# A change to a kernel

A Trainium2 kernel in raw Bass. Each change is traced through the code before it is run; then its result is given, and at the end why.

## The inputs

From the reference program:

~~~python
D_MODEL = 1024
BATCH = 1
SEQ = 128
DEPTH = 1
DEC_BATCH = 1
DEC_SEQ = 512
PAST_LEN = 256
GRID_W = 64
GLA_HEADS = 4
GLA_DK = 64
GLA_DV = 128
GLA_QK = GLA_HEADS * GLA_DK
GLA_V = GLA_HEADS * GLA_DV
GLA_LOWRANK = 16
GLA_GATE_NORM = 16.0
GLA_CHUNK = 64
NA_HEADS = 8
NA_HD = 64
NA_W = NA_HEADS * NA_HD
NA_WIN_ROWS = 8
NA_WIN_COLS = 16
D_FF = 2816
CONV_W = 3
EPS = 1e-6
Q_BLOCK = 128
IN_SIZES = (GLA_QK, GLA_QK, GLA_V, GLA_V, GLA_LOWRANK, GLA_LOWRANK, NA_W, NA_W, NA_W, D_MODEL, D_MODEL)
D_IN = sum(IN_SIZES)
kernel_name = 'hybrid_gla_natten_prefix_dit_step'
_drawn_inputs = setup_inputs
def setup_inputs(seed: int = 0) -> dict:
    key = jax.random.key(seed)
    ks = jax.random.split(key, 28)
    nrm = lambda kk, shape, s=1.0: jax.random.normal(kk, shape, jnp.float32) * s
    gain = lambda kk, shape: 1.0 + 0.02 * jax.random.normal(kk, shape, jnp.float32)
    L = DEPTH
    return {
        'x_prompt': nrm(ks[0], (BATCH, SEQ, D_MODEL)),
        'x_sample': nrm(ks[1], (DEC_BATCH, DEC_SEQ, D_MODEL)),
        'c': nrm(ks[2], (DEC_BATCH, D_MODEL)),
        'cache_na_k': nrm(ks[3], (DEC_BATCH, L, PAST_LEN, NA_HEADS, NA_HD)),
        'cache_na_v': nrm(ks[4], (DEC_BATCH, L, PAST_LEN, NA_HEADS, NA_HD)),
        'state_gla_fwd': nrm(ks[5], (DEC_BATCH, L, GLA_HEADS, GLA_DK, GLA_DV), 2.0),
        'state_gla_bwd': nrm(ks[6], (DEC_BATCH, L, GLA_HEADS, GLA_DK, GLA_DV), 2.0),
        'c_ctx': nrm(ks[7], (D_MODEL,)),
        'w_ada': nrm(ks[8], (L, D_MODEL, 6 * D_MODEL), 0.3 * D_MODEL ** -0.5),
        'b_ada': nrm(ks[9], (L, 6 * D_MODEL), 0.02),
        'g_norm_mix': gain(ks[10], (L, D_MODEL)),
        'w_in': nrm(ks[11], (L, D_MODEL, D_IN), D_MODEL ** -0.5),
        'w_alpha_fwd': nrm(ks[12], (L, GLA_LOWRANK, GLA_QK), GLA_LOWRANK ** -0.5),
        'b_alpha_fwd': nrm(ks[13], (L, GLA_QK), 0.1),
        'w_alpha_bwd': nrm(ks[14], (L, GLA_LOWRANK, GLA_QK), GLA_LOWRANK ** -0.5),
        'b_alpha_bwd': nrm(ks[15], (L, GLA_QK), 0.1),
        'g_gla_norm': gain(ks[16], (L, GLA_DV)),
        'g_q_norm': gain(ks[17], (L, NA_HD)),
        'g_k_norm': gain(ks[18], (L, NA_HD)),
        'rpb': nrm(ks[19], (L, NA_HEADS, 2 * NA_WIN_ROWS - 1, 2 * NA_WIN_COLS - 1), 0.1),
        'w_gla_o': nrm(ks[20], (L, GLA_V, D_MODEL), GLA_V ** -0.5),
        'w_na_o': nrm(ks[21], (L, NA_W, D_MODEL), NA_W ** -0.5),
        'w_out': nrm(ks[22], (L, D_MODEL, D_MODEL), D_MODEL ** -0.5),
        'g_norm_ffn': gain(ks[23], (L, D_MODEL)),
        'w_up': nrm(ks[24], (L, D_MODEL, 2 * D_FF), D_MODEL ** -0.5),
        'w_conv': nrm(ks[25], (L, CONV_W, 2 * D_FF), CONV_W ** -0.5),
        'b_conv': nrm(ks[26], (L, 2 * D_FF), 0.02),
        'w_down': nrm(ks[27], (L, D_FF, D_MODEL), D_FF ** -0.5),
    }
def setup_inputs(seed=0):
    import zlib
    import numpy as np
    out = dict(_drawn_inputs(seed))
    spreads = {}
    factors = {'cache_na_k': 8.0,
     'cache_na_v': 7.984,
     'state_gla_fwd': 8.0,
     'state_gla_bwd': 8.0,
     'g_gla_norm': 37.787,
     'g_q_norm': 8.0,
     'g_k_norm': 8.049,
     'rpb': 8.0,
     'w_na_o': 2.776,
     'g_norm_ffn': 8.0,
     'b_conv': 8.0}
    for name, (base, spread) in spreads.items():
        noise = np.random.default_rng([zlib.crc32(name.encode()), seed]).standard_normal(out[name].shape)
        drawn = base * np.exp(spread * noise) if base else spread * noise
        out[name] = __import__('jax').numpy.asarray(drawn.astype(out[name].dtype))
    for name, factor in factors.items():
        out[name] = (out[name] * factor).astype(out[name].dtype)
    return out
~~~

## The kernel

This version passes the check below. Parts that the changes do not touch are left out, as marked.

~~~python
from contextlib import ExitStack
import concourse.bass as bass
from concourse import mybir
P = 128
F32 = mybir.dt.float32
F32R = mybir.dt.float32r
U8 = mybir.dt.uint8
I32 = mybir.dt.int32
ACT = mybir.ActivationFunctionType
ALU = mybir.AluOpType
AX = mybir.AxisListType
D = 1024
# ... lines 13 to 25 left out
NF = D_FF // P
# ... lines 27 to 43 left out
N_PLAIN = 2
C_WIN = C_UP + 2 * N_PLAIN
H_DOWN = HX + C_WIN + 7 * (NF - N_PLAIN)
L_DOWN = C_WIN + 6 * (NF - N_PLAIN)
# ... lines 48 to 89 left out
def hybrid_dit_step(nc, x_prompt, x_sample, c, cache_k, cache_v, state_f, state_b, c_ctx, w_ada, b_ada,
# ... lines 91 to 93 left out
    with ExitStack() as ctx:
# ... lines 95 to 99 left out
        ident = at("ident", 0, [P])
# ... lines 101 to 153 left out
        S = at("S", R + 87040, [2, 4, 2, DV])
# ... lines 155 to 278 left out
        PA = ctx.enter_context(nc.psum_tensor("PA", [P, 4 * BANK], F32))
# ... lines 280 to 316 left out
        hi_done, lo_done = sem("hi_done"), sem("lo_done")
# ... lines 318 to 323 left out
        rows_set, mod_ps, mod_set, a1_set = sem("rows_set"), sem("mod_ps"), sem("mod_set"), sem("a1_set")
# ... lines 325 to 371 left out
        def _(sp):
            def chunk(slot, n, src, col, free, k=8, src2=None):
                if free is not None:
                    sp.wait_ge(lo_done, free)
# ... lines 376 to 384 left out
            sp.dma_start(ident[:, :], tables[:, 0:128]).then_inc(tab_in, 16)
# ... lines 386 to 418 left out
            def go_chunk(a):
                slot = (C_GO + a) % 2
                sp.wait_ge(lo_done, C_GO + a - 1)
# ... lines 422 to 441 left out
            sp.wait_ge(lo_done, C_GO + 3)
            m_pair(1, ("A11", "A12"))
            sp.wait_ge(lo_done, C_GO + 4)
# ... lines 445 to 457 left out
            def m_freed(p):
                sp.wait_ge(sum_set, 2 * p + 2)
                sp.wait_ge(lo_done, m_low("A12", p))
# ... lines 461 to 475 left out
            def wide_chunk(g, n, src, after, slot):
                c, q = n // (src.shape[1] // 2), n % (src.shape[1] // 2)
                if after:
                    sp.wait_ge(lo_done, g - 1)
# ... lines 480 to 504 left out
            for n in range(6, 8):
                sp.wait_ge(lo_done, out_at(n - 6))
# ... lines 507 to 519 left out
            for j in range(N_PLAIN, NF):
# ... lines 521 to 523 left out
                elif j == 3:
                    sp.wait_ge(lo_done, C_WIN)
                else:
                    sp.wait_ge(lo_done, C_WIN + LOWS["A12", j - 2])
# ... lines 528 to 532 left out
            sp.wait_ge(lo_done, C_WIN + LOWS["S1", NF - 1])
            sp.dma_start(first_raw[0][:, :], w_dn_v[:, 0, 0:512]).then_inc(aside_in, 16)
            for n in range(1, N_DOWN):
                if n < 3:
                    sp.wait_ge(lo_done, C_WIN + LOWS["A12", NF - 1])
                wide_chunk(L_DOWN + n, n, w_dn_v, n >= 3, n % 2 ^ 1)
# ... lines 539 to 542 left out
        def _(pool):
            def lo(slot, ready, k=8, done=1):
                pool.wait_ge(hi_done, ready)
                pool.tensor_tensor(wlo[:, slot, 0:k, :], wraw[:, slot, 0:k, :],
                                   whi[:, slot, 0:k, :].bitcast(F32), ALU.subtract).then_inc(lo_done, done)
# ... lines 548 to 561 left out
            pool.tensor_tensor(third_lo[:, :, :], wraw[:, 1, :, :], third_hi[:, :, :].bitcast(F32), ALU.subtract).then_inc(lo_done, 1)
# ... lines 563 to 600 left out
            def lo_in_parts(slot, ready):
# ... lines 602 to 605 left out
                ins.then_inc(lo_done, 1)
# ... lines 607 to 623 left out
            def m_unit_low(p, name):
# ... lines 625 to 631 left out
                pool.tensor_tensor(m_lo[name], m_value(p, name), m_hi[name].bitcast(F32), ALU.subtract).then_inc(lo_done, 1)
# ... lines 633 to 658 left out
            for c in range(4):
                pool.wait_ge(hi_done, H_NO + c + 1)
                w_hi, w_lo = no_weights(c)
                raw = m_raw[:, c, :, :] if c < 2 else wraw[:, c % 2 ^ 1, :, :]
                pool.tensor_tensor(w_lo, raw, w_hi.bitcast(F32), ALU.subtract).then_inc(lo_done, 1)
            for i, n in enumerate(OUT_CONVERTED):
                if n < 2:
                    lo((C_OUT + n) % 2, HX + C_OUT + i + 1)
                    continue
                raw = out_raw[:, n - 2, :, :] if n < 2 + N_ASIDE else wraw[:, (C_OUT + n) % 2, :, :]
                pool.wait_ge(hi_done, HX + C_OUT + i + 1)
                pool.tensor_tensor(out_lo[n][:, :].unsqueeze(1), raw.rearrange("p k n -> p (k n)").unsqueeze(1),
                                   out_hi[n][:, :].bitcast(F32).unsqueeze(1), ALU.subtract).then_inc(lo_done, 1)
            lo(1, HX + C_UP + 1)
            lo(0, HX + C_UP + 2)
            def first_tokens(k0):
                span = slice(0, 3 * P)
                for k in range(k0, k0 + 4):
                    ins = pool.tensor_tensor(h2f[:, k, span], h_hi[:, k, span].bitcast(F32), h_lo[:, k, span].bitcast(F32), ALU.add)
                ins.then_inc(pooled_set, 1)
            def pair1_low(slot):
                pool.wait_ge(hi_done, HX + C_UP + 4 - slot)
                pool.tensor_tensor(pair1_lo[:, slot, :, :], wraw[:, slot, :, :], pair1_hi[:, slot, :, :].bitcast(F32), ALU.subtract)\
                    .then_inc(lo_done, 1)
            pool.wait_ge(out_used, 4)
            pair1_low(1)
            pair1_low(0)
            pool.wait_ge(x2_set, 2 * NT)
            pool.wait_ge(h2lo_set, NK)
            pool.wait_ge(x2n_set, NT)
            first_tokens(0)
            first_tokens(4)
            def unit_low(j, name):
                if not N_PLAIN <= j < NF:
                    return
                pool.wait_ge(hi_done, HX + C_WIN + HIGHS[name, j])
                if name == "S1":
                    pool.wait_ge(up_ps, BLOCKS + (2 * N_PLAIN + PRODUCTS["P5", j - 1] if j > N_PLAIN else 2))
                pool.tensor_tensor(unit_lo[name], value_of(j, name), unit_hi[name].bitcast(F32), ALU.subtract).then_inc(lo_done, 1)
            def pooled(j, name, x, y, op):
                if not N_PLAIN <= j < NF:
                    return
                if name == "S1" and j > N_PLAIN:
                    pool.wait_ge(sum_set, SUMS["S2", j - 1])
                else:
                    pool.wait_ge(up_ps, BLOCKS + (2 * N_PLAIN + PRODUCTS["P7", j - 1] if j > N_PLAIN else 2))
                pool.wait_ge(pair_in[j % 2], PAIR_LOADS[j % 2] + 64 * (j // 2))
                pool.tensor_tensor(value_of(j, name), value_of(j, x), value_of(j, y), op).then_inc(pooled_set, 1)
            for c in CYCLES:
                unit_low(c, "A12")
                unit_low(c + 1, "A11")
                pooled(c + 1, "S1", "A21", "A22", ALU.add)
                unit_low(c + 1, "S1")
                pooled(c + 1, "S3", "A11", "A21", ALU.subtract)
                unit_low(c + 1, "S3")
                unit_low(c + 1, "A22")
                unit_low(c + 1, "S4")
            for n in range(N_DOWN):
                if n == 0:
                    pool.wait_ge(hi_done, H_DOWN + 1)
                    for k, n0 in ((0, 0), (0, 256), (1, 0), (1, 256)):
                        ins = pool.tensor_tensor(wide(first_lo)[:, k, n0:n0 + 256], first_raw[k][:, n0:n0 + 256],
                                                 wide(first_hi)[:, k, n0:n0 + 256].bitcast(F32), ALU.subtract)
                    ins.then_inc(lo_done, 1)
                else:
                    lo(n % 2 ^ 1, H_DOWN + n + 1)
        @block.tensor
        def _(pe):
            def project(slot, ready, hi, lo, ps, pair, k0=0, k1=8, w0=0, start=True, stop=True, done=None, by=1, whi=whi, wlo=wlo):
                if ready is not None:
                    pe.wait_ge(lo_done, ready)
                for k in range(k0, k1):
                    for b in range(2):
                        out = ps[:, (2 * pair + b) * BANK:(2 * pair + b) * BANK + HALF]
                        tok = slice(b * HALF, (b + 1) * HALF)
                        pe.matmul(out, whi[:, slot, w0 + k, :], hi(k)[:, tok], start=start and k == k0, stop=False)
                        pe.matmul(out, whi[:, slot, w0 + k, :], lo(k)[:, tok], start=False, stop=False)
                    for b in range(2):
                        out = ps[:, (2 * pair + b) * BANK:(2 * pair + b) * BANK + HALF]
                        tok = slice(b * HALF, (b + 1) * HALF)
                        mm = pe.matmul(out, wlo[:, slot, w0 + k, :], hi(k)[:, tok], start=False, stop=stop and k == k1 - 1)
                if done is not None:
                    mm.then_inc(done, by)
            hh = lambda k: h_hi[:, k, :]
            hl = lambda k: h_lo[:, k, :]
            pe.wait_ge(tab_in, 16)
            pe.wait_ge(cvec_in, 16 * 3)
            pe.transpose(PA[:, 1024:1024 + ROWS_1], vec_rows[0:ROWS_1, 1, :], ident[0:ROWS_1, 0:ROWS_1]).then_inc(vec_ps, 1)
            pe.wait_ge(vec_in, 16 * 12)
            pe.wait_ge(cvec_done, 1)
            for s, n in ((0, ROWS_0), (2, ROWS_2)):
                pe.transpose(PA[:, 1024 + s * P:1024 + s * P + n], vec_rows[0:n, s, :], ident[0:n, 0:n]).then_inc(vec_ps, 1)
            for t in range(NT):
                pe.wait_ge(xn_set, t + 1)
                if t >= 3:
                    pe.wait_ge(xt_cp_act, t - 2)
                for f in range(NK):
                    tr = pe.transpose(x_bank(t)[:, f * P:(f + 1) * P], x_rows[:, t, f * P:(f + 1) * P], ident[:, :])
                tr.then_inc(xt_ps, 1)
            def modulation_rows(g):
                if g:
                    pe.wait_ge(rows_set, g)
                pe.wait_ge(ada_in[g], 32)
                for k in range(NK):
                    for a in range(4):
                        mm = pe.matmul(PA[32 * a:32 * a + 32, 1024:1024 + P], cond32[:, k, :],
                                       ada[g][:, k, a * P:(a + 1) * P], start=k == 0, stop=k == NK - 1)
                mm.then_inc(ada_ps, 1)
            def rows_to_columns(g):
                pe.wait_ge(rows_set, g + 1)
                if g:
                    pe.wait_ge(mod_set, 2 * g)
                pe.matmul(PA[:, 1536 + 8 * g:1536 + 8 * g + 8].rearrange("p (a c) -> p a c", c=2), mod_rows[:, g, :],
                          ident[:, :].rearrange("p (a r) -> p a r", a=4)[:, :, 0:2], start=True, stop=True).then_inc(mod_ps, 1)
            def first_tile(n, k):
                pe.wait_ge(hlo_set, k + 1)
                if k == 0:
                    pe.wait_ge(lo_done, n + 1)
                project(n % 2, None, hh, hl, PJ if n == 1 else PA, n % 2, k0=k, k1=k + 1, start=k == 0, stop=k == NK - 1,
                        done=tile_ready if k == NK - 1 else None, by=3 - n)
            def low_rank(g):
                pe.wait_ge(ht_set, 2 * g + 2)
                if g == 0:
                    pe.wait_ge(raw_in[0], 16)
                for k in (2 * g, 2 * g + 1):
                    for b in range(2):
                        c0 = 32 * (2 * b + k % 2)
                        mm = pe.matmul(PJ[c0:c0 + 32, 0:HALF], w_z[:, k, :], h_t[:, k % 4, b * HALF:(b + 1) * HALF],
                                       start=g == 0, stop=g == ADA_GROUPS - 1)
                mm.then_inc(z_ps, 1)
            pe.wait_ge(cond_done, 3)
            pe.wait_ge(vec_done, 1)
            modulation_rows(0)
            rows_to_columns(0)
            modulation_rows(1)
            pe.wait_ge(xt_cp_act, 3)
            pe.wait_ge(xt_cp_dve, 2)
            for g in range(ADA_GROUPS):
                first_tile(1, 2 * g)
                if g < ADA_GROUPS - 1:
                    rows_to_columns(g + 1)
                first_tile(1, 2 * g + 1)
                low_rank(g)
                if g < ADA_GROUPS - 2:
                    first_tile(2, 2 * g)
                    first_tile(2, 2 * g + 1)
                    modulation_rows(g + 2)
                else:
                    first_tile(2, 2 * g)
                    first_tile(2, 2 * g + 1)
            pe.wait_ge(tile_freed, 1)
            project(0, 4, hh, hl, PJ, 1, done=tile_ready, whi=third_hi[:, :, :].unsqueeze(1), wlo=third_lo[:, :, :].unsqueeze(1))
            pe.wait_ge(tile_freed, 3)
            pe.wait_ge(past_in, 16 * 10)
            for j in range(4):
                for b in range(2):
                    tr = pe.transpose(PA[:, j * PAST + b * P:j * PAST + (b + 1) * P], kc_tok[:, b, j * P:(j + 1) * P], ident[:, :])
            tr.then_inc(kct_ps, 1)
            project(0, 5, hh, hl, PJ, 0, done=tile_ready)
            pe.wait_ge(kct_cp, 1)
            pe.wait_ge(ones_in, 32)
            def gate_pair(d):
                if d:
                    pe.wait_ge(la_abs, 2)
                    pe.wait_ge(la_min, 2)
                for m in range(2):
                    for b in range(2):
                        mm = pe.matmul(PA[:, m * 1024 + b * BANK:m * 1024 + b * BANK + HALF],
                                       w_alpha[64 * b:64 * b + 64, 2 * d + m, :], z[64 * b:64 * b + 64, :], start=True, stop=True)
                    mm.then_inc(la_ps, 1)
            gate_pair(0)
            pe.wait_ge(tile_freed, 4)
            project(1, 6, hh, hl, PJ, 1, done=tile_ready)
            gate_pair(1)
            with pe.Fori(0, 3) as i:
                for b in range(2):
                    pe.wait_ge(tile_freed, i * 2 + (b + 5))
                    project(b, i * 2 + (b + 7), hh, hl, PJ, b, done=tile_ready)
            pe.wait_ge(tile_freed, 11)
            project(0, 13, hh, hl, PJ, 0, done=tile_ready)
            def v_rows():
                pe.wait_ge(tile_freed, 9)
                pe.wait_ge(la_abs, 4)
                pe.wait_ge(la_min, 4)
                for t in range(NT):
                    if t == 4:
                        pe.wait_ge(lv_cp, 1)
                    for f in range(4):
                        tr = pe.transpose(level_bank(t % 4)[:, f * P:(f + 1) * P], U[:, 4 + f, t * P:(t + 1) * P], ident[:, :])
                    tr.then_inc(vt_ps, 1)
            def level(n):
                pe.wait_ge(lv_set, n + 1)
                for g, t0 in enumerate((0, 2, 4)):
                    nt = min(2, NT - t0)
                    pe.wait_ge(lv_cp, NT + 6 * (n - 1) + 2 * g + 2 if n else NT)
                    if n == 0 and g == 2:
                        pe.wait_ge(tile_freed, C_NA + 1)
                    for t in range(t0, t0 + nt):
                        for dt in range(2):
                            for r in range(2):
                                o = ((t - t0) * 2 + dt) * P
                                mm = pe.matmul(level_bank(2 * g + r)[:, o:o + P], level_of(n)[64 * r:64 * r + 64, 2 + dt, t * P:(t + 1) * P],
                                               level_of(n)[64 * r:64 * r + 64, dt, t * P:(t + 1) * P], start=True, stop=True)
                                if t == t0 + nt - 1 and dt == 1:
                                    mm.then_inc(lv_ps, 1)
            def key_rows():
                for d in range(2):
                    pe.wait_ge(lv_set, N_LEVEL + d + 1)
                    for g, t0 in enumerate((0, 2, 4)):
                        j = 3 * d + g
                        if j < 4:
                            pe.wait_ge(lv_cp, NT + 6 * (N_LEVEL - 1) + j + 1)
                        else:
                            pe.wait_ge(tile_freed, C_NA + 10)
                        for t in range(t0, min(t0 + 2, NT)):
                            for dt in range(2):
                                o = ((t - t0) * 2 + dt) * P
                                tr = pe.transpose(key_bank(j)[:, o:o + P], lvl[:, d, 2 + dt, t * P:(t + 1) * P], ident[:, :])
# ... lines 877 to 906 left out
            def values_turned(n):
                for f in range(4):
                    tr = pe.transpose(value_bank(n)[:, f * P:(f + 1) * P], nvraw[:, f, NV_TILES[n]:NV_TILES[n] + P], ident[:, :])
# ... lines 910 to 964 left out
            def context_keys():
                pe.wait_ge(sc_mx, 40)
                pe.wait_ge(nqk_set, 8)
                for f in range(4):
                    tr = pe.transpose(PA[:, 2 * BANK + f * P:2 * BANK + (f + 1) * P], nqk[:, 4 + f, SAMPLE:TOK], ident[:, :])
# ... lines 970 to 995 left out
            def probabilities(s):
# ... lines 997 to 1000 left out
                for b in range(4 if i < 4 else 1):
                    for r in range(2):
                        tr = pe.transpose(PJ[:, (2 + r) * BANK + b * P:(2 + r) * BANK + (b + 1) * P],
                                          sc[:, s % 2, r, b * P:(b + 1) * P], ident[:, :])
# ... lines 1005 to 1046 left out
            def columns(j):
# ... lines 1048 to 1050 left out
                pe.matmul(PA[:, 1536:1544].rearrange("p (a c) -> p a c", c=2), rest_rows[:, :],
                          ident[:, :].rearrange("p (a r) -> p a r", a=4)[:, :, 0:2], start=True, stop=True).then_inc(ada2_ps, 1)
# ... lines 1053 to 1082 left out
            for j in range(NK):
                slot = (C_GO + j // 2) % 2
                weights = whi[:, slot, :, :], wlo[:, slot, :, :], og_hi, og_lo
                if j % 2 == 0:
                    pe.wait_ge(lo_done, C_GO + j // 2 + 1)
# ... lines 1088 to 1103 left out
            def mixed(name, p, set_by=None):
# ... lines 1105 to 1117 left out
                else:
                    pe.wait_ge(lo_done, m_low(OF[name], p))
# ... lines 1120 to 1146 left out
            for j in range(NK):
                if j % 2 == 0:
                    pe.wait_ge(lo_done, L_NO + j // 2 + 1)
# ... lines 1150 to 1176 left out
            for n in range(8):
                pe.wait_ge(lo_done, out_at(n))
# ... lines 1179 to 1194 left out
            for n in range(8):
                out_chunk(n, (3, 4))
                if 1 <= n <= 4:
                    if n == 1:
                        pe.wait_ge(x2n_set, 3)
                    for k in (2 * n - 2, 2 * n - 1):
                        if k >= 2:
                            pe.wait_ge(h2t_set, k - 1)
                        for t in range(3):
                            tr = pe.transpose(PA[:, (2 + k % 2) * BANK + t * P:(2 + k % 2) * BANK + (t + 1) * P],
                                              xn[:, t, k * P:(k + 1) * P], ident[:, :])
# ... lines 1206 to 1215 left out
            pe.wait_ge(lo_done, C_UP + 1)
            pe.wait_ge(h2lo_set, NK)
            one_half(1, 0, 0, 0, NK)
            pe.wait_ge(lo_done, C_UP + 2)
# ... lines 1220 to 1222 left out
            for k in range(NK):
                o = (2 * BANK, 3 * BANK, 0, BANK)[k // 2] + k % 2 * 256
                for t in range(2):
                    tr = pe.transpose(PA[:, o + t * P:o + (t + 1) * P], xn[:, t, k * P:(k + 1) * P], ident[:, :])
# ... lines 1227 to 1229 left out
            pe.wait_ge(lo_done, C_UP + 4)
# ... lines 1231 to 1243 left out
            def product(name, j, operand_at):
# ... lines 1245 to 1257 left out
                else:
                    pe.wait_ge(lo_done, C_WIN + LOWS[OF[name], j])
# ... lines 1260 to 1276 left out
            for n in range(N_DOWN):
                c, q = n // 11, n % 11
                pe.wait_ge(lo_done, L_DOWN + n + 1)
# ... lines 1280 to 1301 left out
        def _(act):
# ... lines 1303 to 1554 left out
            def no_high(c):
                w_hi, _ = no_weights(c)
# ... lines 1557 to 1734 left out
            def act_high_part(k):
                if k < 3:
                    act.wait_ge(lo_done, C_WIN + LOWS["A12", NF - 2])
# ... lines 1738 to 1816 left out
        def _(dve):
# ... lines 1818 to 2311 left out
            def gate_product(j):
                dve.wait_ge(silu_set, j + 1)
                dve.wait_ge(conv_step, 4 * j + 4)
                if j == NF - 1:
                    dve.wait_ge(lo_done, L_DOWN + 1)
# ... lines 2317 to 2354 left out
                if name == "U3":
                    dve.wait_ge(conv_step, 4 * (j - 1) + 2)
                if ADDED[name, j] > 1:
                    dve.wait_ge(add_set, ADDED[name, j] - 1)
                dve.tensor_tensor(out, x, ps, ALU.add).then_inc(add_set, 1)
            def far_sum(name, j, part, x, u):
                ps = bank_of(part, j)
                dve.wait_ge(add_set, ADDED[name, j] - 1)
                n0 = SAMPLE - HALF
                dve.tensor_tensor(u[:, 1 + HALF:1 + SAMPLE], x[:, 0:n0], ps[:, 0:n0], ALU.add)
                dve.tensor_tensor(u[:, 2 + SAMPLE:2 + TOK], x[:, n0:HALF], ps[:, n0:HALF], ALU.add).then_inc(add_set, 1)
            def t_set(n, out, x, y):
                dve.tensor_tensor(out, x, y, ALU.subtract).then_inc(h2t_set, 1)
            def t_low(n):
                dve.wait_ge(h2hi_set, 2 * NK + n + 1)
                if n < 3:
                    dve.tensor_tensor(T_lo[:, n], T_val[:, n], T_hi[:, n].bitcast(F32), ALU.subtract).then_inc(h2lo_set, 1)
                else:
                    dve.tensor_tensor(h_lo[:, 0:4, HALF:TOK], h2f[:, 4:8, 0:HALF], h_hi[:, 0:4, HALF:TOK].bitcast(F32), ALU.subtract)\
                       .then_inc(h2lo_set, 1)
            def act_low_part(k):
                dve.wait_ge(acthi_set, k + 1)
                dve.tensor_tensor(act_low(k), prod[:, k, :], act_high(k).bitcast(F32), ALU.subtract).then_inc(actlo_set, 1)
            dve.wait_ge(pooled_set, 2 * M_PAIRS + 1)
            t_set(0, T_val[:, 0], h2f[:, 0:4, HALF:TOK], h2f[:, 0:4, 0:HALF])
            dve.wait_ge(pooled_set, 2 * M_PAIRS + 2)
            dve.wait_ge(h2t_set, 2 * NK + 1)
            t_set(1, T_val[:, 1], h2f[:, 4:8, HALF:TOK], T_val[:, 0])
            t_set(2, T_val[:, 2], h2f[:, 4:8, HALF:TOK], h2f[:, 0:4, HALF:TOK])
            dve.wait_ge(h2t_set, 2 * NK + 2)
            t_set(3, h2f[:, 4:8, 0:HALF], h2f[:, 4:8, 0:HALF], T_val[:, 1])
            t_low(0)
            second_sum(2)
            conv(0, 1)
            dve.wait_ge(h2t_set, 2 * NK + 4)
            t_low(1)
            second_low(2)
            conv(0, 0)
            gate_product(0)
            fourth_sum(2)
            t_low(2)
            t_low(3)
            conv(1, 1)
            near = slice(1, 1 + HALF)
            def first_sums(c):
                near_sum("U2", c, "P6", ua[:, c % 2, near], tmp[:, :])
                near_sum("U3", c, "P7", tmp[:, :], ug[:, near])
                near_sum("U4", c, "P5", tmp[:, :], tmp[:, :])
                far_sum("C22", c, "P5", ug[:, near], ug)
            def last_sum(c):
                near_sum("C11", c, "P2", ua[:, c % 2, near], ua[:, c % 2, near])
            for c in range(N_PLAIN, NF + 1):
                if c == NF:
                    last_sum(c - 1)
                    act_low_part(3)
                    conv(c - 1, 1)
                if c < NF:
                    first_sums(c)
                    if c == N_PLAIN:
                        second_sum(c + 1)
                conv_ahead(c - 1, 0)
                if c == NF - 1:
                    act_low_part(0)
                    near_sum("C21", c, "P4", ug[:, near], ug[:, near])
                    act_low_part(1)
                    far_sum("C12", c, "P3", tmp[:, :], ua[:, c % 2, :])
                conv_behind(c - 1, 0)
                if c > N_PLAIN:
                    second_sum(c + 1)
                gate_product(c - 1)
                second_low(c + 1)
                if c < NF - 1:
                    near_sum("C21", c, "P4", ug[:, near], ug[:, near])
                    far_sum("C12", c, "P3", tmp[:, :], ua[:, c % 2, :])
                fourth_sum(c + 1)
                if c == NF - 1:
                    act_low_part(2)
                elif c < NF:
                    last_sum(c)
                    conv(c, 1)
            for k in range(4, 10):
                act_low_part(k)
            for k in range(10, NF):
                act_low_part(k)
            dve.wait_ge(gates_in, 32)
            for e in range(2 * NT):
                dve.wait_ge(dn_done, e + 1)
                if e >= 2:
                    dve.wait_ge(y_set, e - 1)
                residual(e, 2 * NT, DOWN_BANK[DOWN_ORDER[e]], *DOWN_ORDER[e], g2_rows,
                         down_diag[:, e % 2, :, :].rearrange("p a n -> p (a n)"), y_set)
_INS = ["x_prompt", "x_sample", "c", "cache_na_k", "cache_na_v", "state_gla_fwd", "state_gla_bwd", "c_ctx", "w_ada",
        "b_ada", "g_norm_mix", "w_in", "w_alpha_fwd", "b_alpha_fwd", "w_alpha_bwd", "b_alpha_bwd", "g_gla_norm",
        "g_q_norm", "g_k_norm", "rpb", "w_gla_o", "w_na_o", "w_out", "g_norm_ffn", "w_up", "w_conv", "b_conv", "w_down"]
_OUTS = [(1, CONTEXT, D), (1, SAMPLE, D), (1, 1, CONTEXT, NH, HD), (1, 1, CONTEXT, NH, HD),
         (1, 1, GH, DK, DV), (1, 1, GH, DK, DV)]
def constant_tables():
    import numpy as np
    p = np.arange(P)
    tables = np.zeros((P, 384 + 896 + 2), np.float32)
    tables[:, 0:128] = np.eye(P)
    tables[:, 128:256] = 1
    tables[:, 256:384] = p[:, None] // HD == p[None, :] // HD
    tables[:, 1280:1282] = p[:, None] % 2 == np.arange(2)[None, :]
    col = p % GC
    for at_, first, group, offsets in ((384, 1, None, (-1, 0, 1)), (768, 0, 0, (0, 1)), (1024, 3, 3, (-1, 0))):
        for n, o in enumerate(offsets):
            q = first * GC + col[:, None]
            k = (first + o) * GC + col[None, :]
            start = np.clip(q - WC // 2, 0, GRID_W - WC)
            tables[:, at_ + n * P:at_ + (n + 1) * P] = np.where((k >= start) & (k < start + WC), 0, MASKED)
    masks = np.zeros((P, N_LEVEL, P), np.uint8)
    masks[:, 0, :] = np.eye(P)
    for n in range(1, N_LEVEL):
        w = 64 >> (n - 1)
        b = p // w
        masks[:, n, :] = (b[:, None] // 2 == b[None, :] // 2) & (b[:, None] != b[None, :])
    return tables, masks.view(np.int32)
def kernel(**inputs):
    import numpy as _np
    import concourse.bacc as _bacc
    from concourse import mybir as _mybir
    from concourse.bass_utils import run_bass_kernel_spmd as _run
    nc = _bacc.Bacc("TRN2", target_bir_lowering=False, num_devices=1)
    arrays, args = {}, []
    def add(name, a):
        arrays[f"in_{name}_dram"] = a
        args.append(nc.dram_tensor(f"in_{name}_dram", a.shape, _mybir.dt.from_np(a.dtype), kind="ExternalInput").ap())
    for name in _INS:
        add(name, _np.ascontiguousarray(inputs[name]))
    for name, table in zip(("tables", "level_masks"), constant_tables()):
        add(name, table)
    for i, shape in enumerate(_OUTS):
        args.append(nc.dram_tensor(f"out_{i}_dram", shape, F32, kind="ExternalOutput").ap())
    hybrid_dit_step(nc, *args)
    r = _run(nc, [arrays], core_ids=[0])
    return tuple(r.results[0][f"out_{i}_dram"] for i in range(len(_OUTS)))
~~~

## The check

Each version is built for the chip and then run in the instruction-level simulator with its race detector on. The run must end, and the outputs must be finite and agree with the reference within bounds. A version can fail by a data race, a semaphore race, a deadlock, NaN or inf, wrong values, a read of memory that it has not written, or a refusal by the build. The simulator fills memory that was never written with NaN and refuses most reads of bytes that still belong to an earlier tile. The race detector takes semaphore waits and drains, with what follows from them, as order. Queue order serves between TensorE's matmuls and transposes, except in the row-tile case below; on another engine it does not order a compute instruction's write after an earlier compute instruction's read, whatever the distance. It also counts as data races, when nothing orders them, two engines on one PSUM bank and 32-partition quadrant, reads included; two matmuls from different row tiles of one tiling mode into one bank and quadrant; and two Pool instructions in which different Q7 cores both read or both write the same 16 partitions, the cores being counted from each operand's start partition. A wait on an engine's compute instruction covers its earlier compute instructions. Most reads of SBUF or PSUM bytes last written under another tensor's name are refused, padding included.

## Change 1, to the kernel above

~~~diff
--- before.py
+++ after.py
@@ -741,13 +741,18 @@
                     mm.then_inc(done, by)
             hh = lambda k: h_hi[:, k, :]
             hl = lambda k: h_lo[:, k, :]
+            def unused(n):
+                for _ in range(n):
+                    pe.transpose(PA[:, 1536:1536 + P], ident[:, :], ident[:, :])
             pe.wait_ge(tab_in, 16)
             pe.wait_ge(cvec_in, 16 * 3)
             pe.transpose(PA[:, 1024:1024 + ROWS_1], vec_rows[0:ROWS_1, 1, :], ident[0:ROWS_1, 0:ROWS_1]).then_inc(vec_ps, 1)
+            unused(24)
             pe.wait_ge(vec_in, 16 * 12)
             pe.wait_ge(cvec_done, 1)
             for s, n in ((0, ROWS_0), (2, ROWS_2)):
                 pe.transpose(PA[:, 1024 + s * P:1024 + s * P + n], vec_rows[0:n, s, :], ident[0:n, 0:n]).then_inc(vec_ps, 1)
+            unused(8)
             for t in range(NT):
                 pe.wait_ge(xn_set, t + 1)
                 if t >= 3:
@@ -789,8 +794,11 @@
             pe.wait_ge(cond_done, 3)
             pe.wait_ge(vec_done, 1)
             modulation_rows(0)
+            unused(4)
             rows_to_columns(0)
+            unused(16)
             modulation_rows(1)
+            unused(4)
             pe.wait_ge(xt_cp_act, 3)
             pe.wait_ge(xt_cp_dve, 2)
             for g in range(ADA_GROUPS):
~~~

### Trace

1. The diff, hunk by hunk.
- Hunk 1 defines `unused(n)`: n transposes of `ident[:, :]` into `PA[:, 1536:1536 + P]`, with no wait and no increment. It calls `unused(24)` after the `vec_rows` slot 1 transpose and `unused(8)` after the slot 0 and 2 transposes.
- Hunk 2 calls `unused(4)` after `modulation_rows(0)`, `unused(16)` after `rows_to_columns(0)` and `unused(4)` after `modulation_rows(1)`.
- Semaphores, tags and allocations are unchanged. The only PSUM touched is PA columns 1536 to 1663, all 128 partitions.

2. Operand legality. `ident` is `[P]` wide, F32, in SBUF, and the passing transposes already use `ident[:, :]` as the identity. The output is 128 fp32 columns, 512 bytes. A bank is 512 fp32 values, so 1536 starts PA's bank 3 and the write ends at 1663, within that bank. TensorE may write PSUM. This closes.

3. Who writes `ident` first? `sp.dma_start(ident[:, :], tables[:, 0:128]).then_inc(tab_in, 16)` fills it, and `pe.wait_ge(tab_in, 16)` precedes `unused(24)`. This closes on that wait.

4. `unused(24)`. The neighbour before it writes `PA[:, 1024:1024 + ROWS_1]`, which is bank 2, and increments `vec_ps`. A reader of that result touches bank 2, while the added writes touch bank 3. No printed access to bank 3 comes earlier. The writes among themselves are TensorE in program order, with full-height operands in one row tile. No conflict is shown.

5. `unused(8)`. The slot 0 and 2 transposes start at 1024 and 1280 and are `ROWS_0` and `ROWS_2` columns wide, each at most 128. They end by 1408, again in bank 2. Does the x transpose loop use bank 3? `x_bank(t)` is in left-out lines. Each bank pair holds 1024 columns, and t = 0..4 (NT is 640/128 = 5), with reuse at t >= 3. Its placement cannot be read here, so nothing is concluded from it.

6. `unused(4)` after `modulation_rows(0)`. That function accumulates into `PA[32 * a:32 * a + 32, 1024:1024 + P]`, bank 2, with `start` and `stop` inside k = 0..7. The added transposes write bank 3, so they cannot clear its has_written bits. The later `rows_to_columns(0)` matmul has `start=True, stop=True` and overwrites its eight columns in queue order. This closes.

7. `unused(16)` after `rows_to_columns(0)`. With g = 0 that call waits `rows_set` >= 1 and writes `PA[:, 1536:1544]`, then increments `mod_ps` to 1. The result is the column form of the modulation and has to be read out of PSUM by VectorE or ScalarE. The reader's own lines are left out, but its release is printed: `if g: pe.wait_ge(mod_set, 2 * g)`. For g = 1, TensorE waits `mod_set` >= 2 before writing `PA[:, 1544:1552]`, for g = 2 it waits >= 4, and so on. These guard the same bank against the previous reader, even though the columns are disjoint.

8. Is there any such wait before the sixteen added writes? The sequence on the queue is: matmul into 1536:1544 with `mod_ps` = 1, then immediately transpose into 1536:1664, sixteen times. There is no `mod_set` wait between them. The reader starts once `mod_ps` reaches 1, exactly when TensorE begins the first of the sixteen. The reader's columns 1536 to 1543 lie inside the write, so both the bytes and the bank are shared on all four quadrants. The Trainium skill's PSUM page says a TensorE write and another engine's access on one bank and quadrant at once raise `PSUM_COLLISION`, and asks for semaphore guarding by bank. Nothing guards it here.

9. Could a following wait help? `modulation_rows(1)` waits `rows_set` >= 1, already met inside `rows_to_columns(0)`, and `ada_in[1]` >= 32, a load. It comes after the sixteen anyway. The final `unused(4)` follows it and also has no `mod_set` wait. The first one, for g = 1, is in `rows_to_columns(1)` inside the `ADA_GROUPS` loop, after `first_tile(1, 0)`. So this call is unordered with the reader too.

10. Effect on values: if the transposes win, columns 1536 to 1543 hold identity entries rather than modulation values, so scales and shifts would be finite but wrong. That is a consequence of the same missing order, and depends on timing.

11. Weighing. The unordered pair in step 8 exists on every schedule, since no semaphore path leads from the reader back to TensorE before the writes; wrong values are a second, timing-dependent symptom. No deadlock arises, because no semaphore count changes. The forecast is a data race on PA's bank 3 between the added transposes after `rows_to_columns(0)` and the read of its result.

Verdict before the run: it fails with a data race (chance of passing: 4 in 100).

### Result

The version failed with a data race.

~~~text
PsumBankConflict: PSUM bank conflict (core 0): DVE READ(PA) and the earlier PE WRITE(PA) both use PSUM bank 7, partitions 0-31, and nothing orders them: the earlier instruction is PE instruction #128 and engine DVE is only synchronized with PE instructions through #112.
Prior Instruction I-1506 :  PE Matmult out=[dt.float32@PA_set+1536:[[2048, 128], [1, 128]]] in=[dt.float32@ident_49_set:[[128, 128], [1, 128]], dt.float32@ident_49_set:[[128, 128], [1, 128]]] start_tensor_calc=True stop_tensor_calc=True is_transpose=True tile_size=(128, 128) tile_position=(0, 0) 
Current Instruction I-9934 : DVE TensorTensor wait:S[mod_ps]>=1 out=[dt.float32@mod_53_set+16:[[96, 128], [1, 4]]] in=[dt.float32@PA_set+1540:[[2048, 128], [1, 4]], dt.float32@vec_52_set+92:[[384, 128], [1, 2], [0, 2]]] op=AluOpType.mult  update:S[mod_set]++1
~~~

## Trying a fix

Steps 7 to 9 found it: PE #128 is the last of `unused(16)`, sixteen past #112, the `rows_to_columns(0)` matmul. DVE I-9934, released by `mod_ps` >= 1, reads `PA` from 1540 in PSUM bank 7, PA's bank 3. The following `unused(4)` has the same gap.

~~~diff
--- before.py
+++ after.py
@@ -742,7 +742,7 @@
             hh = lambda k: h_hi[:, k, :]
             hl = lambda k: h_lo[:, k, :]
-            def unused(n):
+            def unused(n, o=1536):
                 for _ in range(n):
-                    pe.transpose(PA[:, 1536:1536 + P], ident[:, :], ident[:, :])
+                    pe.transpose(PA[:, o:o + P], ident[:, :], ident[:, :])
             pe.wait_ge(tab_in, 16)
             pe.wait_ge(cvec_in, 16 * 3)
@@ -797,6 +797,7 @@
             unused(4)
             rows_to_columns(0)
-            unused(16)
+            unused(16, 1024)
             modulation_rows(1)
+            pe.wait_ge(mod_set, 2)
             unused(4)
             pe.wait_ge(xt_cp_act, 3)
~~~

The sixteen transposes move to PA's bank 2, released by `rows_set` >= 1, on which `modulation_rows(1)` already relies before overwriting it with `start`. The last four wait `mod_set` >= 2, the release `rows_to_columns(1)` uses for bank 3. The new wait could deadlock only if left-out code sets `mod_set` after needing later TensorE work, which is unlikely. A left-out reader that these counts do not cover is the remaining risk. Chance of passing: 88 in 100.

The patched version passed the check.

The pass confirms that the patched filler calls meet no unordered PSUM access; it was not run on a chip. The patch cures the fault and keeps all 56 transposes. Bank 2 is free under `rows_set` >= 1, and bank 3 under `mod_set` >= 2. It gives up some overlap: the last four no longer run while that read is pending. The bank move and the new wait were only run together. That no left-out reader escapes these counts rested on left-out lines.

## Why change 1 failed

The check and the Trainium skill's PSUM page both ask that two engines on one bank and quadrant be ordered. Before the change, the next write to that bank was `rows_to_columns(1)`, behind `if g: pe.wait_ge(mod_set, 2 * g)`. The page measures a TensorE write beside a VectorE read as a collision in which the reader mostly gets wrong data. The fillers also overwrite the columns being read, so a chip would be harmed whenever the accesses meet or the fillers come first (not run).

The trace in hindsight. The forecast was right. Steps 7 and 8 decided it, and both hold. Step 7 inferred the reader, whose lines are left out, from its printed release, and the message supplies it: a DVE multiply into `mod_53` that updates `mod_set`. Step 5 left `x_bank(t)` open. The patched version still runs the three earlier calls into bank 3 and passed, so their writes raised nothing. The unordered `unused(4)` of step 9 was mended in the same patch and not run separately, and the overwritten values of step 10 were not observed.

To carry over. When filler matmuls or transposes are added to a TensorE queue, find for each call the other engines' accesses to the same PSUM bank and quadrants and check that each is ordered against the call: either before it, by a wait for its release or by other waits that imply it, or after it, as by the other engine's wait on a TensorE matmul or transpose issued after the call; a release wait placed later in the queue does not cover the call.
